# A change to a kernel

A Trainium2 kernel in raw Bass. Each change is traced through the code before it is run; then its result is given, and at the end why.

## The inputs

From the reference program:

~~~python
D_MODEL = 1024
BATCH = 1
SEQ = 512
DEPTH = 2
HEAD_DIM = 64
FOX_HEADS = (3 * D_MODEL) // (8 * HEAD_DIM)
FOX_WIDTH = FOX_HEADS * HEAD_DIM
DIFF_QK_DIM = 32
DIFF_V_DIM = 2 * DIFF_QK_DIM
DIFF_HEADS = D_MODEL // (4 * DIFF_V_DIM)
DIFF_WIDTH = DIFF_HEADS * DIFF_V_DIM
SGU_HEAD_DIM = 64
SGU_WIDTH = D_MODEL - FOX_WIDTH - DIFF_WIDTH
SGU_HEADS = SGU_WIDTH // SGU_HEAD_DIM
CHUNK = 128
Q_BLOCK = 128
IN_COLS = 3 * FOX_WIDTH + FOX_HEADS + 3 * DIFF_WIDTH + 2 * SGU_WIDTH
D_FF = 2816
ALPHA = (2 * DEPTH) ** 0.25
BETA = (8 * DEPTH) ** -0.25
LN_EPS = 1e-5
NEG_INF = -1e30
kernel_name = 'hybrid_fox_diff_sgu_macaron_deepnorm'
_drawn_inputs = setup_inputs
def setup_inputs(seed: int = 0) -> dict:
    key = jax.random.key(seed)
    ks = jax.random.split(key, 32)
    L, D, F = DEPTH, D_MODEL, D_FF
    def nrm(k, shape, scale):
        return jax.random.normal(k, shape, jnp.float32) * scale
    def gain(k, shape):
        return 1.0 + nrm(k, shape, 0.02)
    return {
        'x': nrm(ks[0], (BATCH, SEQ, D), 1.0),
        'ffn_a_w_gate': nrm(ks[1], (L, D, F), D ** -0.5),
        'ffn_a_w_up': nrm(ks[2], (L, D, F), D ** -0.5),
        'ffn_a_w_down': nrm(ks[3], (L, F, D), BETA * F ** -0.5),
        'norm_a_g': gain(ks[4], (L, D)),
        'norm_a_b': nrm(ks[5], (L, D), 0.02),
        'w_in': nrm(ks[6], (L, D, IN_COLS), D ** -0.5),
        'fox_f_bias': jax.random.uniform(ks[7], (L, FOX_HEADS), jnp.float32, 1.0, 4.0),
        'diff_lambda_q1': nrm(ks[8], (L, DIFF_QK_DIM), 0.1),
        'diff_lambda_k1': nrm(ks[9], (L, DIFF_QK_DIM), 0.1),
        'diff_lambda_q2': nrm(ks[10], (L, DIFF_QK_DIM), 0.1),
        'diff_lambda_k2': nrm(ks[11], (L, DIFF_QK_DIM), 0.1),
        'diff_norm_g': gain(ks[12], (L, DIFF_WIDTH)),
        'sgu_norm_g': gain(ks[13], (L, SGU_WIDTH)),
        'sgu_norm_b': nrm(ks[14], (L, SGU_WIDTH), 0.02),
        'sgu_w_s': nrm(ks[15], (L, SGU_HEADS, CHUNK, CHUNK), CHUNK ** -0.5),
        'sgu_b_s': 1.0 + nrm(ks[16], (L, SGU_HEADS, CHUNK), 0.1),
        'w_out': nrm(ks[17], (L, D, D), BETA * D ** -0.5),
        'norm_m_g': gain(ks[18], (L, D)),
        'norm_m_b': nrm(ks[19], (L, D), 0.02),
        'ffn_b_w_gate': nrm(ks[20], (L, D, F), D ** -0.5),
        'ffn_b_w_up': nrm(ks[21], (L, D, F), D ** -0.5),
        'ffn_b_w_down': nrm(ks[22], (L, F, D), BETA * F ** -0.5),
        'norm_b_g': gain(ks[23], (L, D)),
        'norm_b_b': nrm(ks[24], (L, D), 0.02),
    }
def setup_inputs(seed=0):
    import zlib
    import numpy as np
    out = dict(_drawn_inputs(seed))
    spreads = {}
    factors = {'diff_lambda_q1': 2.923,
     'diff_lambda_k1': 7.174,
     'diff_lambda_q2': 3.924,
     'diff_lambda_k2': 3.282,
     'diff_norm_g': 22.378,
     'sgu_norm_g': 32.903,
     'sgu_norm_b': 33.629,
     'sgu_b_s': 2.892}
    for name, (base, spread) in spreads.items():
        noise = np.random.default_rng([zlib.crc32(name.encode()), seed]).standard_normal(out[name].shape)
        drawn = base * np.exp(spread * noise) if base else spread * noise
        out[name] = __import__('jax').numpy.asarray(drawn.astype(out[name].dtype))
    for name, factor in factors.items():
        out[name] = (out[name] * factor).astype(out[name].dtype)
    return out
~~~

## The kernel

This version passes the check below. Parts that the changes do not touch are left out, as marked.

~~~python
from contextlib import ExitStack
import math
import numpy as np
import concourse.bass as bass
from concourse import mybir
ALU = mybir.AluOpType
ACT = mybir.ActivationFunctionType
F32 = mybir.dt.float32
F32R = mybir.dt.float32r
AX = mybir.AxisListType
P = 128
L = 2
D = 1024
S = 512
F = 2816
NT = S // P
NC = D // P
NPAIR = F // P // 2
HD = 64
FOX_H, DIFF_H, SGU_H = 6, 4, 6
FOX_W, DIFF_W, SGU_W = FOX_H * HD, DIFF_H * HD, SGU_H * HD
MIX = DIFF_W + 2 * SGU_W + FOX_H
FOX_P, DIFF_P = FOX_H // 2, DIFF_H // 2
# ... lines 24 to 29 left out
C_DQ = C_FF + FOX_H
C_DK, C_DV, C_Z = C_DQ + DIFF_W, C_DQ + 2 * DIFF_W, C_DQ + 3 * DIFF_W
NAT_COLS = [[(C_Z + SGU_W, SGU_W), (C_FF, FOX_H), (C_FV, 122)],
# ... lines 33 to 35 left out
NAT_N = [sum(n for _, n in cols) for cols in NAT_COLS]
F_AT = SGU_W
V_PARTS = [(SGU_W + FOX_H, 0, 122), (SGU_W, 122, 128), (0, 250, 390)]
# ... lines 39 to 41 left out
BODIES = FOX_P + DIFF_P
A_FFN, A_NAT, A_QK, A_WO, A_FFN2, A_ALL = (int(x) for x in np.cumsum([0, NPAIR, NPROJ, BODIES, 1, NPAIR]))
# ... lines 44 to 47 left out
PLAIN = 1
SEVENS = NPAIR - PLAIN
Y_WO, Y_FFN2, Y_ALL = PLAIN, PLAIN + 1, 2 * PLAIN + 1
STEPS = 2 * NT
FILL = 3
A_NATS = [A_NAT, A_NAT + 2, A_NAT + 3]
A_QKS = [A_NAT + 1] + [A_QK + b for b in range(1, BODIES)]
# ... lines 55 to 57 left out
PAIRS = [FOX_P + DIFF_AT.index(b) if b in DIFF_AT else b // 2 for b in range(BODIES)]
ALL = BODIES * STEPS
RMS_AT = {2: (2, 3, 4, 6), 4: (2, 3, 4, 5)}
ROWS = 32
STACK = 3 * ROWS + 1
# ... lines 63 to 68 stand in the diff
HALF = S // 2
OUT_BANKS = [(0, 1, 2, 3), (4, 5, 6, 7)]
OUT_DVE, OUT_ACT = (0, 2), (1, 3)
SEVEN = [("A11", "B11"), ("S3", "T3"), ("S1", "T1"), ("S2", "T2"), ("A12", "B21"), ("A22", "T4"), ("S4", "B22")]
A_AT = {k: i for i, k in enumerate(("A11", "S3", "S1", "S2", "A12", "A22", "S4"))}
S_AT = {k: i for i, k in enumerate(("S3", "S4", "S1", "S2"))}
B_AT = {k: i for i, k in enumerate(("T1", "B11", "B21", "B22"))}
T_AT = {k: i for i, k in enumerate(("T2", "T3", "T4"))}
# ... lines 77 to 79 left out
def build(nc, x_in, a_w, b_w, d_w, gb_row, gb_col, mix_row, mix_col, ws_in, lamv, out):
    ctx = ExitStack()
    with ctx:
        def sb(name, shape, dt=F32):
            return ctx.enter_context(nc.sbuf_tensor(name, shape, dt))
        def sem(name):
            return ctx.enter_context(nc.semaphore(name))
        stacks = nc.dram_tensor("stacks", [BODIES, 2, STACK, 4, S], F32, kind="Internal").ap()
        psum = ctx.enter_context(nc.psum_tensor("psum", [P, 8, 512], F32))
        bank = [psum[:, i, :] for i in range(8)]
# ... lines 90 to 92 left out
        xhi = sb("xhi", [P, NC, S], F32R)
        xlo = sb("xlo", [P, NC, S], F32R)
# ... lines 95 to 98 left out
        vals = sb("vals", [P, NT, FOX_W + DIFF_W])
        thi = sb("thi", [P, 3 * 512], F32R)
        gbr = sb("gbr", [P, 2, D])
        gbc = sb("gbc", [P, 2, NC])
        mix = sb("mix", [P, MIX + NT * 2 * HD])
        mixc = sb("mixc", [P, SGU_H])
# ... lines 105 to 111 stand in the diff
        free = sb("free", [P, 8])
        ahead = sb("ahead", [P, 16])
        eps = sb("eps", [P, 1])
        qscale = sb("qscale", [P, BODIES])
        half = sb("half", [P, 4 * DIFF_H])
        brow = sb("brow", [P, S], F32R)
# ... lines 118 to 127 left out
        grs = sb("grs", [P, NT])
        flog = sb("flog", [P, NT, FOX_H])
        fneg = sb("fneg", [P, NT, FOX_H])
# ... lines 131 to 136 stand in the diff
        wlam = sb("wlam", [P, STEPS])
        lamp = sb("lamp", [P, L, 2, 2, 32])
        lams = sb("lams", [P, L, 2])
        lame = sb("lame", [P, L, 2])
        nlam = sb("nlam", [P, L])
        olam = sb("olam", [P, L])
        ilam = sb("ilam", [P, L])
# ... lines 144 to 173 left out
        y_done = sem("y_done")
        y_free = sem("y_free")
# ... lines 176 to 200 left out
        f_ok = sem("f_ok")
        fneg_ok = sem("fneg_ok")
# ... lines 203 to 208 stand in the diff
        b0_hi = sem("b0_hi")
        zo_ok = sem("zo_ok")
# ... lines 211 to 229 left out
        qk_ok = sem("qk_ok")
# ... lines 231 to 241 left out
        yt_ok = sem("yt_ok")
# ... lines 243 to 277 left out
        sum_q = {k: nat[:, i, :].rearrange("p (a n) -> p a n", a=2) for i, k in enumerate((0, 2, 3, 1))}
        silu = {"A": s32[:, 0, :], "B": s32[:, 1, :]}
        h32 = {"A": s32[:, 2, :], "B": s32[:, 3, :]}
        hhi = {"A": hl[:, 0, :], "B": hl[:, 2, :]}
# ... lines 282 to 287 stand in the diff
        stack = [w_[:, :].rearrange("p (t n) -> p t n", t=4) for w_ in (whi["D"], wlo["D"])]
        diff_g = mixr[:, 0:DIFF_W]
# ... lines 290 to 298 left out
        def is_diff(G):
            return G // STEPS in DIFF_AT
        def count(l, G, m):
            if m == 0:
                return l * ALL + G + 1
            return l * DIFF_P * STEPS + sum(is_diff(g) for g in range(G + 1))
        block = ctx.enter_context(nc.Block())
        @block.sync
        def _(sp):
            w_in_dram = {"A": a_w, "B": b_w, "D": d_w}
            def fill(s, n):
                if s == "A" and isinstance(n, int) and n == 0:
                    for h, half_landed in enumerate((a0_landed, landed["A"])):
# ... lines 312 to 338 left out
            sp.dma_start(lamp[:, :, :, :, :], lamv.broadcast_to([P, L, 2, 2, 32])).then_inc(lam_landed, 16)
# ... lines 340 to 344 left out
            for l in range(L):
                fill("B", l * B_ALL)
                fill("D", l * D_ALL)
                if l == 0:
                    sp.wait_ge(pos_ok, 1 + DIFF_H)
                    for b in range(BODIES):
                        for h in range(2):
                            sp.dma_start(stacks[b, h, STACK - 1:STACK, 0:2, :],
                                         vals[0:1, 0:2, 0:S]).then_inc(rows_put, 16)
# ... lines 354 to 368 left out
                def put(b, tile, order, put_ok):
                    for s in range(4):
                        for j, part in enumerate(order):
                            sp.dma_start(stacks[b, s // 2, j * ROWS:(j + 1) * ROWS, tile + s % 2, :],
                                         part[s * ROWS:(s + 1) * ROWS, :].bitcast(F32)).then_inc(put_ok, 16)
                def put_query(b):
                    hi, lo = stage(b)[0:2]
                    sp.wait_ge(qk_ok, (l * BODIES + b) * 2 + 1)
                    put(b, 0, (hi, hi, lo), q_put)
                def put_key(b):
                    hi, lo = stage(b)[2:4]
                    sp.wait_ge(qk_ok, (l * BODIES + b) * 2 + 2)
# ... lines 381 to 396 left out
                fill("A", l * A_ALL + A_QK + 2)
                for b in range(1, BODIES):
                    put_query(b)
                    put_key(b)
                    fill("A", l * A_ALL + A_QK + b + 2)
                    if b == 2:
                        fill("B", l * B_ALL + B_WO + 1)
                fill("D", l * D_ALL + D_FFN2)
                fill("B", l * B_ALL + B_FFN2)
# ... lines 406 to 409 left out
            for i in range(NT):
# ... lines 411 to 415 left out
                sp.dma_start(out[:, c, HALF:S], out_half[1][:, c, :]).then_inc(out_done, 16)
            sp.wait_ge(out_done, 16 * (2 + NT))
        @block.gpsimd
        def _(pool):
            g = nc.gpsimd
            n = 0
            def done(ins):
                nonlocal n
                n += 1
                ins.then_inc(const_ok, 1)
            g.memset(ident[:, :], 0.0).then_inc(ident_ok, 1)
            pool.wait_ge(ident_ok, 1)
# ... lines 428 to 434 stand in the diff
            done(g.memset(alpha[:, :], ALPHA))
            done(g.memset(eps[:, :], EPS))
            done(g.memset(mone[:, :], -1.0))
            done(g.memset(vals[0:1, 0:2, 0:S], -1.0))
            done(g.memset(mv[:, :, :], 0.0))
            g.memset(rstd[:, :], 1.0).then_inc(rstd_ok, NT)
            g.memset(nmr[:, :], 0.0).then_inc(nmr_ok, NT)
            for l in range(L):
                done(g.memset(olam[:, l:l + 1], 1.0 - LAM_INIT[l]))
                done(g.memset(ilam[:, l:l + 1], LAM_INIT[l]))
            for p in range(BODIES):
                done(g.memset(qscale[:, p:p + 1], (HD // 2) ** -0.5 if p in DIFF_AT else HD ** -0.5))
# ... lines 447 to 453 stand in the diff
                   allow_small_or_imprecise_dtypes=True).then_inc(pos_ok, 1)
            assert n == CONSTS
            pool.wait_ge(pos_ok, 1)
            for h in range(DIFF_H):
                pool.wait_ge(pos_ok, 1 + h)
                g.tensor_tensor(brow[32 * h:32 * h + 1, :], pos, slopes[64:65, h:h + 1].broadcast_to([1, S]),
# ... lines 460 to 503 left out
            for l in range(L):
# ... lines 505 to 514 left out
                def half_lo(s, h, ready, n, lo_done):
                    pool.wait_ge(ready, n)
                    c = slice(h * D, h * D + D)
                    g.tensor_tensor(wlo[s][:, c], raw[s][:, c], whi[s][:, c].bitcast(F32), ALU.subtract).then_inc(lo_done, 1)
                def query_half(b):
                    half_lo("A", 0, qw_hi_ok, l * BODIES + b, qw_ok)
                def key_half(b):
                    half_lo("A", 1, hi_ok["A"], l * A_ALL + A_QK + b + 1, lo_ok["A"])
                def load_stack(b, h):
# ... lines 524 to 529 left out
                    else:
                        pool.wait_ge(y_done, (l * Y_ALL + Y_WO) * 8 + AHEAD)
# ... lines 532 to 538 left out
                pool.wait_ge(c_put, 16 * 2 * FOX_H * (l + 1))
# ... lines 540 to 545 left out
                for h, lo_done in enumerate((None, lo_ok["B"])):
                    pool.wait_ge(hi_ok["B"], l * B_ALL + B_WO + 1)
                    c = slice(h * D, h * D + D)
                    ins = g.tensor_tensor(wlo["B"][:, c], raw["B"][:, c], whi["B"][:, c].bitcast(F32), ALU.subtract)
# ... lines 550 to 567 left out
                g.tensor_tensor(wlo["A"][:, :], raw["A"][:, :], whi["A"][:, :].bitcast(F32),
                                ALU.subtract).then_inc(lo_ok["A"], 1)
# ... lines 570 to 574 left out
        def _(act):
            a = nc.scalar
            def split(s, n):
                act.wait_ge(landed[s], n * 16 + 16)
                a.activation(whi[s][:, :], raw[s][:, :], ACT.Copy).then_inc(hi_ok[s], 1)
            def split_half(n, h, step):
# ... lines 581 to 583 left out
                a.activation(whi["A"][:, t], raw["A"][:, t], ACT.Copy).then_inc(step, 1)
            def first_tile(h):
# ... lines 586 to 591 left out
                a.activation(a0_half(whi["A"][:, :], h), a0_half(raw["A"][:, :], h), ACT.Copy).then_inc(ready, 1)
# ... lines 593 to 613 left out
            def ffn(l, f):
                turn_z(3 * l + 2 * f, l * B_ALL + f * B_FFN2, l * Y_ALL + f * Y_FFN2)
                if (l, f) == (0, 0):
                    act.wait_ge(landed["B"], 16)
                    a.activation(a0_half(whi["B"][:, :], 0), a0_half(raw["B"][:, :], 0), ACT.Copy).then_inc(b0_hi, 1)
                    a.activation(a0_half(whi["B"][:, :], 1), a0_half(raw["B"][:, :], 1), ACT.Copy).then_inc(hi_ok["B"], 1)
# ... lines 620 to 622 left out
                    for w in range(2):
                        a.activation(gbr[:, w, :], gbr[:, w, :], ACT.Copy, scale=ALPHA).then_inc(rs_step, 1)
                def last_pair():
# ... lines 626 to 633 left out
                    a.activation(hhi["A"], h32["A"], ACT.Copy).then_inc(hhi_ok["A"], 1)
# ... lines 635 to 638 left out
                    for h in range(2):
                        act.wait_ge(h32_ok["B"], it * 2 + h + 1 + AHEAD)
                        a.activation(hhi["B"][:, h * 256:h * 256 + 256], h32["B"][:, h * 256:h * 256 + 256],
                                     ACT.Copy).then_inc(hhi_ok["B"], 1)
                def gather(n, k):
# ... lines 644 to 646 left out
                    a.activation(sum_q[k], psum[:, 4 + k % 2 * 2:6 + k % 2 * 2, :], ACT.Copy, scale=0.5).then_inc(m_free, 1)
                def seven(i, begin=False):
# ... lines 649 to 654 left out
                    a.activation(hi7[:, A_AT["A11"], :], h32["A"][:, 0:HALF], ACT.Copy).then_inc(a1_hi, 1)
                    act.wait_ge(s3_ok, n + 1)
                    a.activation(hi7[:, A_AT["S3"], :], sums[:, S_AT["S3"], :], ACT.Copy).then_inc(a1_hi, 1)
# ... lines 658 to 660 left out
                    a.activation(thi[:, :], tsum, ACT.Copy).then_inc(thi_ok, 1)
# ... lines 662 to 666 left out
                    a.activation(hi7[:, A_AT["A12"]:A_AT["A22"] + 1, :],
                                 h32["B"].rearrange("p (a n) -> p a n", a=2), ACT.Copy).then_inc(a2_hi, 1)
                    act.wait_ge(s12_ok, 2 * n + 2)
                    a.activation(hi7[:, A_AT["S1"]:A_AT["S2"] + 1, :],
                                 sums[:, S_AT["S1"]:S_AT["S2"] + 1, :], ACT.Copy).then_inc(s12_hi, 1)
                    act.wait_ge(s4_ok, n + 1)
                    a.activation(hi7[:, A_AT["S4"], :], sums[:, S_AT["S4"], :], ACT.Copy).then_inc(s4_hi, 1)
# ... lines 674 to 688 left out
            for l in range(L):
                ffn(l, 0)
                turn_z(3 * l + 1, l * B_ALL + B_NAT, l * Y_ALL + Y_WO)
                def query(b):
                    act.wait_ge(q_done, l * BODIES + b + 1)
                    if b:
                        act.wait_ge(q_put, 16 * 12 * (l * BODIES + b))
                    a.activation(stage(b)[0], bank[6][:, :], ACT.Copy, scale=qscale[:, b:b + 1]).then_inc(qhi_ok, 1)
                def key(b):
                    act.wait_ge(used["A"], l * AU_ALL + A_QKS[b] + 1)
                    if b:
                        act.wait_ge(k_put, 16 * 12 * (l * BODIES + b))
                    a.activation(stage(b)[2], bank[7][:, :], ACT.Copy).then_inc(khi_ok, 1)
                def query_half(b):
                    if b > 1:
                        act.wait_ge(q_done, l * BODIES + b)
                    split_half(l * A_ALL + A_QK + b, 0, qw_hi_ok)
                def key_half(b):
                    if b > 1:
                        act.wait_ge(used["A"], l * AU_ALL + A_QK + b)
                    split_half(l * A_ALL + A_QK + b, 1, hi_ok["A"])
                act.wait_ge(used["A"], l * AU_ALL + A_NATS[0] + 1)
                split("A", l * A_ALL + A_QKS[0])
                for j in range(NPROJ):
                    lo, at, n_ = V_PARTS[j]
                    if j == NPROJ - 1:
                        act.wait_ge(used["A"], l * AU_ALL + A_NATS[j] + 1)
                        query_half(1)
                        key_half(1)
# ... lines 718 to 726 left out
                    for t in range(NT):
# ... lines 728 to 730 left out
                        elif j == 1:
                            a.activation(nat[:, t, Y_SGU:Y_SGU + SGU_W], src[:, 0:SGU_W], ACT.Gelu_apprx_tanh)
                        a.activation(vals[:, t, at:at + n_], src[:, lo:lo + n_], ACT.Copy).then_inc(nat_free["AAB"[j]], 1)
                    if j == 0:
                        act.wait_ge(y_done, (l * Y_ALL + Y_WO) * 8 + AHEAD)
# ... lines 736 to 738 left out
                        key(0)
                        act.wait_ge(fneg_ok, l + 1)
# ... lines 741 to 746 stand in the diff
                    for m in range(2 if is_diff(G) else 1):
                        act.wait_ge(max_ok[m], count(l, G, m))
# ... lines 749 to 754 left out
                def p_out(G):
# ... lines 756 to 758 left out
                    a.activation(pt[G % 2][:, 0:w], bank[4 + G % 2][:, 0:w], ACT.Copy).then_inc(p_ok, 1)
                def y_hi(i):
                    act.wait_ge(yt_done, l * NC + i + 1)
                    c = (EARLY + LATE)[i][0]
                    b = 6 + i % 2 if i < len(EARLY) else 1 + 2 * (i % 2)
                    a.activation(xhi[:, c, :], bank[b][:, :], ACT.Copy).then_inc(ythi_ok, 1)
                def wo_half(s, n, h):
                    act.wait_ge(landed[s], n * 16 + 16)
                    c = slice(h * D, h * D + D)
                    ins = a.activation(whi[s][:, c], raw[s][:, c], ACT.Copy)
# ... lines 769 to 774 left out
                for w in range(2):
                    a.activation(gbr[:, w, :], gbr[:, w, :], ACT.Copy, scale=ALPHA).then_inc(rs_step, 1)
                query(1)
                query_half(2)
# ... lines 779 to 795 stand in the diff
                        if k in (NT, NT + 1):
                            act.wait_ge(s_done[0], count(l, ALL - STEPS + NT - 1, 0))
# ... lines 798 to 802 left out
                y_hi(NC - 1)
# ... lines 804 to 813 left out
            act.wait_ge(gbc_landed, 16 * 3 * L + 16)
            for i in range(NT):
                turned_back(0, i)
            for i in OUT_ACT:
                turned_back(1, i)
# ... lines 819 to 824 stand in the diff
                for (shi, slo), (mhi, mlo) in pairs:
                    for a_, b_ in ((shi, mhi), (shi, mlo), (slo, mhi)):
                        k += 1
                        ins = t_.matmul(out_, a_, b_, start=(start and k == 1), stop=(stop and k == n), skip_group_check=check)
# ... lines 829 to 831 left out
            def x(c, lo=0, n=S):
                return xhi[:, c, lo:lo + n], xlo[:, c, lo:lo + n]
            def turn_z(q, h, y):
                src = res if (q, h) == (0, 1) else nat
                for t in range(2):
                    if (q, h) == (0, 1):
                        pe.wait_ge(x2_landed, 16)
                    elif h == 0:
                        pe.wait_ge(za_ok, 3 * q + t + 1)
                    elif t == 0:
# ... lines 842 to 844 left out
                    for i in range(NT):
                        b = HALF_BANKS[h][i]
                        if t == 0 and (b >= 6 or h == 0 and b >= 4):
                            pe.wait_ge(y_free, y * 8 + b - 3)
                        elif t == 0 and h == 1:
                            pe.wait_ge(x32_ok, q * 2 * NC + 2 * i + 2)
                        for c in (2 * i, 2 * i + 1):
                            lo = (c % 2) * HALF + t * P
                            ins = t_.transpose(bank[b][:, lo:lo + P], src[:, 2 * h + t, c * P:c * P + P], ident[:, :])
# ... lines 854 to 872 left out
            def outputs(y, parts, only):
                def part(o, n):
                    stat, slot, off, _ = parts[n]
                    t, hf = divmod(o, 2)
                    if n == 0:
                        pe.wait_ge(y_free, y * 8 + o + 1)
# ... lines 879 to 925 left out
            def late_output(l, o, n):
                t, hf = divmod(o, 2)
                c, s, off = LATE[n]
                if n == 0:
                    pe.wait_ge(y_free, (l * Y_ALL + Y_WO) * 8 + o + 1)
# ... lines 931 to 940 left out
            def late_weights(l, n):
                pe.wait_ge(yt_ok, l * NC + len(EARLY) + n + 1)
# ... lines 943 to 952 left out
            def ffn(l, f):
# ... lines 954 to 975 left out
                pe.wait_ge(y_free, (l * Y_ALL + f * Y_FFN2) * 8 + 4)
# ... lines 977 to 982 left out
            def project(l, b):
                n = l * A_ALL + A_QKS[b]
                for g in range(2):
                    if g == 0 and b:
                        pe.wait_ge(qw_ok, l * BODIES + b)
                    else:
                        pe.wait_ge(lo_ok["A"], n + 1 + AHEAD)
                    if b:
                        pe.wait_ge(qk_ok, (l * BODIES + b - 1) * 2 + g + 1)
                    k = 0
                    for c in range(NC):
                        (shi, slo), (mhi, mlo) = w("A", (g * NC + c) * P, P), x(c)
                        for a_, b_ in ((shi, mhi), (shi, mlo), (slo, mhi)):
                            k += 1
                            ins = t_.matmul(bank[6 + g][:, :], a_, b_, start=(k == 1), stop=(k == 3 * NC))
                            if k == 3 * NC:
                                ins.then_inc(*((used["A"], 1) if g else (q_done, 1)))
                            if k % FILL == 0:
                                yield
            def turn_y(l, i):
                c = (EARLY + LATE)[i][0]
                if i < len(EARLY):
                    b = 6 + i % 2
                else:
                    b = 1 + 2 * (i % 2)
                    if i < len(EARLY) + 2:
                        pe.wait_ge(mixp_ok, (l + 1) * DIFF_P * STEPS)
                if i % len(EARLY) >= 2:
                    pe.wait_ge(yt_ok, l * NC + i - 1)
                if c < FOX_P:
                    pe.wait_ge(o_ok, l * ALL + (PAIRS.index(c) + 1) * STEPS + AHEAD)
                elif c < FOX_P + DIFF_P:
                    pe.wait_ge(y_ok, l * DIFF_P + c - FOX_P + 1 + AHEAD)
                for t in range(NT):
                    ins = t_.transpose(bank[b][:, t * P:t * P + P], nat[:, t, c * P:c * P + P], ident[:, :])
                ins.then_inc(yt_done, 1)
            def early_output(l, u, n):
                t, hf = divmod(u, 2)
# ... lines 1021 to 1026 stand in the diff
                    ins.then_inc(wo_done, 1)
                if u == 7 and n == 1:
# ... lines 1029 to 1047 stand in the diff
                    hh, t = divmod(k, NT)
                    n_ = (t + 1) * P
                    tile = stack[hh]
                    if t == 0:
                        pe.wait_ge(stacked[hh], 32 * (l * BODIES + b + 1))
                    maps = 2 if is_diff(G) else 1
                    for m in range(maps):
# ... lines 1055 to 1057 left out
                        for n in (range(2) if maps == 1 else (m,)):
                            t_.matmul(bank[i][:, 0:n_], tile[0:STACK, n, t * P:t * P + P], tile[0:STACK, 2 + n, 0:n_],
                                      start=(n == 0 or maps == 2), stop=False)
                        t_.matmul(bank[i][:, t * P:n_], identr[:, :], maskr[:, :], start=False, stop=True).then_inc(s_done[m], 1)
                def turn_p(G):
# ... lines 1063 to 1067 left out
                    for e in range(G % NT + 1):
                        ins = t_.transpose(bank[4 + G % 2][:, e * P:e * P + P], s32[:, 2 * (G % 2), e * P:e * P + P], ident[:, :])
                    ins.then_inc(pt_done, 1)
                def values(G):
                    b, k = divmod(G, STEPS)
# ... lines 1073 to 1075 left out
                    for e in range(t + 1):
                        ins = t_.matmul(bank[4 + G % 2][:, 0:HD], pt[G % 2][:, e * P:e * P + P], vals[:, e, vc:vc + HD],
                                        start=(e == 0), stop=(e == t))
                    ins.then_inc(pv_done, 1)
                for G in range(ALL):
                    b, k = divmod(G, STEPS)
# ... lines 1082 to 1120 left out
            for l in range(L):
                ffn(l, 0)
                def natural(j, halved=False):
# ... lines 1124 to 1140 left out
                    if halved:
                        first(3 * l + 1, l * Y_ALL + Y_WO, n_a, lambda h, c: half_group("A", h, c),
# ... lines 1143 to 1148 left out
                    if j == 2:
                        pe.wait_ge(nat_free["B"], l * NT + AHEAD)
                        pe.wait_ge(qk_ok, l * BODIES * 2 + 2)
# ... lines 1152 to 1154 left out
                    for i, c in enumerate(order):
# ... lines 1156 to 1159 left out
                        ins = chunk(i, c)
                        if c == max(order, key=lambda c_: (c_ < KHALF, order.index(c_))):
                            ins.then_inc(used["A"], 1)
# ... lines 1163 to 1172 stand in the diff
                    pass
                natural(1)
                natural(2)
# ... lines 1176 to 1178 left out
                for h in range(SGU_H):
                    o = bank[1 + h // 2][:, (h % 2) * 256:(h % 2) * 256 + 256].rearrange("p (c n) -> p c n", c=NT)
                    ins = t_.matmul(o, wsr[:, h * P:h * P + P], nat[:, :, h * HD:h * HD + HD], start=True, stop=True)
# ... lines 1182 to 1184 left out
                for _ in project(l, 1):
                    pass
                pe.wait_ge(sgu_out, l * SGU_H + SGU_H)
                pe.wait_ge(c_ok, l + 1)
# ... lines 1189 to 1194 stand in the diff
                    pe.wait_ge(zo_ok, t + 1)
                if (h, t) == (1, 0):
                    pe.wait_ge(y_free, L * Y_ALL * 8 + 4)
                for i in range(NT):
                    for k in range(2):
                        c = 2 * i + k
                        ins = t_.transpose(bank[OUT_BANKS[h][i]][:, k * HALF + t * P:k * HALF + t * P + P],
                                           nat[:, 2 * h + t, c * P:c * P + P], ident[:, :])
# ... lines 1203 to 1208 left out
        def _(dve):
            v = nc.vector
            def f32(ap):
                return ap.bitcast(F32)
            def split(s, n):
                dve.wait_ge(hi_ok[s], n + 1)
                v.tensor_tensor(wlo[s][:, :], raw[s][:, :], f32(whi[s][:, :]), ALU.subtract).then_inc(lo_ok[s], 1)
            def first_tile(h):
# ... lines 1217 to 1222 left out
                v.tensor_tensor(a0_half(wlo["A"][:, :], h), a0_half(raw["A"][:, :], h), f32(a0_half(whi["A"][:, :], h)),
                                ALU.subtract).then_inc(ready, 1)
            def half_chunk(q, h, c):
# ... lines 1226 to 1230 left out
                def lo():
                    dve.wait_ge(xhi_ok, n)
                    v.tensor_tensor(xlo[:, c - 1, t], x32[c - 1], f32(xhi[:, c - 1, t]), ALU.subtract).then_inc(x_ok, 1)
# ... lines 1234 to 1242 left out
            def last_tile(q):
                last = NT - 1
                v.tensor_scalar(nat[:, last, :], res[:, last, :], mv[:, last, 0:1], rstd[:, last:last + 1],
                                ALU.subtract, ALU.mult).then_inc(zd_ok, 1)
            def turn(q, b_fill, begun):
# ... lines 1248 to 1255 left out
                if q == 0:
# ... lines 1257 to 1260 left out
                    v.tensor_tensor(a0_half(wlo["B"][:, :], 1), a0_half(raw["B"][:, :], 1), f32(a0_half(whi["B"][:, :], 1)),
                                    ALU.subtract).then_inc(lo_ok["B"], 1)
# ... lines 1263 to 1273 left out
            def last_outputs(l, j, y, scale):
                q = 3 * l + j
                dve.wait_ge(y_free, y * 8 + 4)
                def stats(o):
                    t, hf = divmod(o, 2)
                    dve.wait_ge(y_free, y * 8 + 4 + o + 1)
# ... lines 1280 to 1289 left out
                ends = (l, j) == (L - 1, 2)
# ... lines 1291 to 1307 left out
                    stats(7)
            def ffn(l, f):
# ... lines 1310 to 1315 stand in the diff
                    i = NPAIR - 1
                    it = l * 2 * NPAIR + f * NPAIR + i
# ... lines 1318 to 1323 left out
                    v.tensor_tensor(hlo["A"], h32["A"], f32(hhi["A"]), ALU.subtract).then_inc(h_ok["A"], 1)
# ... lines 1325 to 1329 left out
                    for h in range(2):
                        t = slice(h * 256, h * 256 + 256)
                        dve.wait_ge(hhi_ok["B"], n * 2 + h + 1 + AHEAD)
                        v.tensor_tensor(hlo["B"][:, t], h32["B"][:, t], f32(hhi["B"][:, t]), ALU.subtract).then_inc(h_ok["B"], 1)
# ... lines 1334 to 1345 left out
                def weight_sums(n, d, k):
                    b12, b11, b21, b22 = (raw["D"][:, i * 512:i * 512 + 512] for i in range(4))
                    t2, t3, t4 = (tsum[:, i * 512:i * 512 + 512] for i in range(3))
                    if k == 0:
                        dve.wait_ge(landed["D"], d * 16 + 16)
                        v.tensor_tensor(t3, b22, b12, ALU.subtract).then_inc(t_ok, 1)
                        v.tensor_tensor(b12, b12, b11, ALU.subtract).then_inc(t_ok, 1)
                    else:
                        dve.wait_ge(t_ok, 4 * n + 2)
                        v.tensor_tensor(t2, b22, b12, ALU.subtract).then_inc(t_ok, 1)
                        dve.wait_ge(t_ok, 4 * n + 3)
                        v.tensor_tensor(t4, t2, b21, ALU.subtract).then_inc(t_ok, 1)
# ... lines 1358 to 1388 left out
                def seven(i, begin=False, more=True):
# ... lines 1390 to 1400 left out
                    v.tensor_tensor(s3, a11, a21, ALU.subtract).then_inc(s3_ok, 1)
# ... lines 1402 to 1412 left out
                    v.tensor_tensor(tlo, tsum, f32(thi[:, :]), ALU.subtract).then_inc(tlo_ok, 1)
# ... lines 1414 to 1420 left out
                    v.tensor_tensor(s2, s1, a11, ALU.subtract).then_inc(s12_ok, 1)
                    dve.wait_ge(s12_ok, 2 * n + 2)
                    v.tensor_tensor(s4, a12, s2, ALU.subtract).then_inc(s4_ok, 1)
# ... lines 1424 to 1469 left out
            for b in range(4):
                v.memset(free[0:1, b:b + 1], 0.0).then_inc(y_free, 1)
# ... lines 1472 to 1482 left out
            v.tensor_tensor(nlam[:, :], lame[:, :, 1], lame[:, :, 0], ALU.subtract).then_inc(lam_step, 1)
            dve.wait_ge(lam_step, 3)
            dve.wait_ge(const_ok, CONSTS)
            v.tensor_tensor(nlam[:, :], nlam[:, :], ilam[:, :], ALU.subtract).then_inc(lam_step, 1)
            first_tile(0)
            dve.wait_ge(lam_step, 4)
            for l in range(L):
# ... lines 1490 to 1496 left out
                def query(b):
                    dve.wait_ge(qhi_ok, l * BODIES + b + 1)
                    v.scalar_tensor_tensor(out=stage(b)[1], in0=bank[6][:, :], scalar=qscale[:, b:b + 1],
                                           in1=f32(stage(b)[0]), op0=ALU.mult, op1=ALU.subtract).then_inc(qk_ok, 1)
                def key(b):
                    dve.wait_ge(khi_ok, l * BODIES + b + 1)
                    v.tensor_tensor(stage(b)[3], bank[7][:, :], f32(stage(b)[2]), ALU.subtract).then_inc(qk_ok, 1)
                for t in range(NT):
                    dve.wait_ge(nat_free["A"], l * 2 * NT + t + 1 + AHEAD)
                    v.tensor_tensor(flog[:, t, :], bank[t + NAT_BANK[0]][:, F_AT:F_AT + FOX_H], f_bias, ALU.add).then_inc(f_ok, 1)
# ... lines 1507 to 1517 left out
                split("A", l * A_ALL + A_NATS[1])
                key(0)
# ... lines 1520 to 1525 stand in the diff
                                    ALU.subtract, ALU.mult).then_inc(gn_ok, 1)
                for t in range(NT):
# ... lines 1528 to 1533 left out
                v.tensor_tensor(brow[32:32 + FOX_H, :], bank[4][0:FOX_H, :], f32(brow[0:FOX_H, :]),
                                ALU.subtract).then_inc(c_ok, 1)
# ... lines 1536 to 1544 left out
                def y_lo(i):
                    dve.wait_ge(ythi_ok, l * NC + i + 1)
                    c = (EARLY + LATE)[i][0]
                    b = 6 + i % 2 if i < len(EARLY) else 1 + 2 * (i % 2)
                    v.tensor_tensor(xlo[:, c, :], bank[b][:, :], f32(xhi[:, c, :]), ALU.subtract).then_inc(yt_ok, 1)
# ... lines 1550 to 1554 left out
                def rms(p, stage):
# ... lines 1556 to 1558 left out
                    if stage == 0:
                        dve.wait_ge(o_ok, l * ALL + (DIFF_AT[p] + 1) * STEPS + AHEAD)
# ... lines 1561 to 1572 left out
                    else:
                        dve.wait_ge(dgs_ok, l + 1)
                        for t in range(NT):
                            dve.wait_ge(dn_ok, pair * NT + t + 1)
                            ins = v.tensor_tensor(yd[:, t, :], yd[:, t, :], diff_g[:, p * 2 * HD:(p + 1) * 2 * HD], ALU.mult)
# ... lines 1578 to 1585 left out
                def inverse(G):
                    dve.wait_ge(exp_ok[0], count(l, G, 0))
                    i = 2 * (G % 2)
                    v.reciprocal(rinv[:, G % STEPS, 0:1], rsum[:, i:i + 1]).then_inc(rinv_ok, 1)
                def mix(G):
                    i = 2 * (G % 2)
                    j = G % STEPS
# ... lines 1593 to 1602 left out
                def output(G):
                    b, j = divmod(G, STEPS)
# ... lines 1605 to 1610 left out
                    v.tensor_scalar(o, b_[:, 0:HD], rinv[:, j, 0:1], None, ALU.mult).then_inc(o_ok, 1)
                query(1)
                dve.wait_ge(nlam1_ok, l + 1)
# ... lines 1614 to 1620 stand in the diff
                    if G and not is_diff(G - 1):
                        inverse(G - 1)
                    if G >= 2:
                        output(G - 2)
                    if is_diff(G):
                        mix(G)
                    if k == 0 and b + 1 < BODIES:
# ... lines 1628 to 1636 stand in the diff
                        rms(DIFF_AT.index(b - 1), RMS_AT[b].index(k))
                inverse(ALL - 1)
                output(ALL - 2)
# ... lines 1640 to 1642 left out
                y_lo(NC - 1)
                dve.wait_ge(wo_free, l * 8 + 8)
                last_outputs(l, 1, l * Y_ALL + Y_WO, 1.0)
                ffn(l, 1)
            for t in (2, 3):
                dve.wait_ge(rstd_ok, NT * 3 * L + t + 1)
                v.tensor_scalar(nat[:, t, :], res[:, t, :], mv[:, t, 0:1], rstd[:, t:t + 1],
                                ALU.subtract, ALU.mult).then_inc(zo_ok, 1)
            dve.wait_ge(gbc_landed, 16 * 3 * L + 16)
# ... lines 1652 to 1657 left out
CONSTS = 8 + 2 * L + BODIES + DIFF_H + 2
# ... lines 1659 to 1717 left out
~~~

## The check

Each version is built for the chip and then run in the instruction-level simulator with its race detector on. The run must end, and the outputs must be finite and agree with the reference within bounds. A version can fail by a data race, a semaphore race, a deadlock, NaN or inf, wrong values, a read of memory that it has not written, or a refusal by the build. The simulator fills memory that was never written with NaN and refuses most reads of bytes that still belong to an earlier tile. The race detector takes semaphore waits and drains, with what follows from them, as order. Queue order serves between TensorE's matmuls and transposes, except in the row-tile case below; on another engine it does not order a compute instruction's write after an earlier compute instruction's read, whatever the distance. It also counts as data races, when nothing orders them, two engines on one PSUM bank and 32-partition quadrant, reads included; two matmuls from different row tiles of one tiling mode into one bank and quadrant; and two Pool instructions in which different Q7 cores both read or both write the same 16 partitions, the cores being counted from each operand's start partition. A wait on an engine's compute instruction covers its earlier compute instructions. Most reads of SBUF or PSUM bytes last written under another tensor's name are refused, padding included.

## Change 1, to the kernel above

~~~diff
--- before.py
+++ after.py
@@ -63,6 +63,7 @@
 EARLY = [(7, "B", 0), (0, "B", D), (5, "A", 0), (6, "A", D)]
 LATE = [(3, "D", 0), (1, "D", D), (4, "B", 0), (2, "B", D)]
 EARLY_BODY = 3
+EARLY_TURNS = [0, 1, 1, 2]
 WHOLE = 6
 LATE_TURNS = {1: 4, 2: 5, STEPS - 1: 6}
 LATE_BANK = [0, 2, 6, 7, 4, 5, 6, 7]
@@ -105,7 +106,7 @@
         ident = sb("ident", [P, P])
         identr = sb("identr", [P, P], F32R)
         maskr = sb("maskr", [P, P], F32R)
-        since = sb("since", [P, 7 * P])
+        since = sb("since", [P, 7 * P], F32R)
         slopes = sb("slopes", [P, DIFF_H])
         alpha = sb("alpha", [P, 1])
         idle = sb("idle", [P, 10])
@@ -131,6 +132,8 @@
         fexp = sb("fexp", [P, NT, FOX_H])
         fln = sb("fln", [P, NT, FOX_H])
         lf = sb("lf", [P, NT, FOX_H])
+        lfhi = sb("lfhi", [P, NT, FOX_H], F32R)
+        lflo = sb("lflo", [P, NT, FOX_H], F32R)
         negm = sb("negm", [P, 4])
         rsum = sb("rsum", [P, 4])
         rinv = sb("rinv", [P, STEPS, 2])
@@ -203,6 +206,8 @@
         fexp_ok = sem("fexp_ok")
         fln_ok = sem("fln_ok")
         lf_ok = sem("lf_ok")
+        lfhi_ok = sem("lfhi_ok")
+        lflo_ok = sem("lflo_ok")
         a0_landed = sem("a0_landed")
         a0_hi = sem("a0_hi")
         a0_lo = sem("a0_lo")
@@ -282,6 +287,7 @@
         hlo = {"A": hl[:, 1, :], "B": hl[:, 3, :]}
         qhi, qlo, khi, klo = (hl[:, i, :] for i in range(4))
         pt = [s32[:, 1, :], s32[:, 3, :]]
+        steps = vals[:, 2:4, :].rearrange("p a n -> p (a n)")[:, 0:7 * P]
         pos = res[64:65, 0, 0:S]
         mask = res[:, 1, 0:P]
         stages = [[wlo["D"][:, i * S:(i + 1) * S] for i in range(4)], [qhi, qlo, khi, klo]]
@@ -428,7 +434,7 @@
             g.affine_select(out=ident[:, :], in_=ident[:, :], compare_op=ALU.not_equal, fill=1.0, base=0,
                             pattern=[[-1, P]], channel_multiplier=1).then_inc(ident_ok, 1)
             done(g.memset(mask, 0.0))
-            done(g.memset(since[:, :], 1.0))
+            done(g.memset(steps, 1.0))
             for h in range(DIFF_H):
                 done(g.memset(slopes[:, h:h + 1], -SLOPES[h]))
             done(g.memset(half[:, :], -0.5))
@@ -447,7 +453,7 @@
             pool.wait_ge(const_ok, n)
             done(g.affine_select(out=mask, in_=mask, compare_op=ALU.is_ge, fill=NEG, base=0,
                                  pattern=[[-1, P]], channel_multiplier=1))
-            done(g.affine_select(out=since[:, :], in_=since[:, :], compare_op=ALU.is_ge, fill=0.0, base=-3 * P,
+            done(g.affine_select(out=steps, in_=steps, compare_op=ALU.is_ge, fill=0.0, base=-3 * P,
                                  pattern=[[1, 7 * P]], channel_multiplier=-1))
             pool.wait_ge(const_ok, n)
             g.iota(pos, pattern=[[1, S]], base=0, channel_multiplier=0,
@@ -741,6 +747,8 @@
                         a.activation(fexp[:, :, :], fneg[:, :, :], ACT.Exp).then_inc(fexp_ok, 1)
                         act.wait_ge(fexp_ok, l + 1)
                         a.activation(fln[:, :, :], fexp[:, :, :], ACT.Ln, bias=1.0).then_inc(fln_ok, 1)
+                        act.wait_ge(lf_ok, l + 1)
+                        a.activation(lfhi[:, :, :], lf[:, :, :], ACT.Copy).then_inc(lfhi_ok, 1)
                         act.wait_ge(cum_done, l + 1)
                         a.activation(brow[0:FOX_H, :], bank[4][0:FOX_H, :], ACT.Copy).then_inc(chi_ok, 1)
                 def exp(G):
@@ -779,17 +787,23 @@
                 for G in range(ALL):
                     b, k = divmod(G, STEPS)
                     exp(G)
+                    if b == EARLY_BODY and k == 0:
+                        y_hi(0)
                     if G:
                         p_out(G - 1)
                     if k == 0 and b + 1 < BODIES:
                         key(b + 1)
-                        key_half(b + 2)
+                        if b < EARLY_BODY:
+                            key_half(b + 2)
                     if k == NT and b < EARLY_BODY:
                         query(b + 2)
                         query_half(b + 3)
-                    if b == EARLY_BODY and k < 2:
-                        y_hi(2 * k)
-                        y_hi(2 * k + 1)
+                    if b == EARLY_BODY and k == 1:
+                        y_hi(1)
+                        y_hi(2)
+                        key_half(b + 2)
+                    if b == EARLY_BODY and k == 2:
+                        y_hi(3)
                     if b == BODIES - 1:
                         if k in LATE_TURNS:
                             y_hi(LATE_TURNS[k])
@@ -819,6 +833,9 @@
         @block.tensor
         def _(pe):
             t_ = nc.tensor
+            def idle_products(n):
+                for _ in range(n):
+                    t_.transpose(bank[4][:, 0:P], ident[:, :], ident[:, :])
             def product(out_, pairs, start=True, stop=True, check=False):
                 n = 3 * len(pairs)
                 k = 0
@@ -1021,6 +1038,8 @@
                 c, s, off = EARLY[n]
                 if n == 0 and u >= 2:
                     pe.wait_ge(wo_free, l * 8 + u - 1)
+                elif n == 0:
+                    pe.wait_ge(yt_ok, l * NC + 3 + u)
                 ins = product(bank[6 + u % 2][:, :], [(x(c, t * P, P), w(s, off + hf * 512, 512))],
                               start=(n == 0), stop=(n == len(EARLY) - 1))
                 if n == len(EARLY) - 1:
@@ -1029,19 +1048,26 @@
                     ins.then_inc(wo_b_done, 1)
             def early(l):
                 pe.wait_ge(qk_ok, (l + 1) * BODIES * 2 - 1)
-                for i in range(len(EARLY)):
-                    if i == 1:
-                        pe.wait_ge(qk_ok, (l + 1) * BODIES * 2)
-                    turn_y(l, i)
-                    yield
-                pe.wait_ge(yt_ok, l * NC + len(EARLY))
+                turn_y(l, 0)
+                yield
+                yield
+                pe.wait_ge(qk_ok, (l + 1) * BODIES * 2)
+                turn_y(l, 1)
+                turn_y(l, 2)
+                yield
+                yield
+                turn_y(l, 3)
+                yield
                 pe.wait_ge(lo_ok["B"], l * B_ALL + B_WO + 1 + AHEAD)
                 for u in range(8):
                     for n in range(len(EARLY) if u < WHOLE else 2):
+                        if u == 0:
+                            pe.wait_ge(yt_ok, l * NC + n + 1)
                         if n == 2:
                             pe.wait_ge(lo_ok["A"], l * A_ALL + A_WO + 1 + AHEAD)
                         early_output(l, u, n)
-                        yield
+                        if (u, n) != (4, 0):
+                            yield
             def heads(l):
                 def scores(G):
                     b, k = divmod(G, STEPS)
@@ -1163,10 +1189,11 @@
                         elif c == NC - 1:
                             ins.then_inc(used["B"], 1)
                 def cumulate():
-                    pe.wait_ge(lf_ok, l + 1)
+                    pe.wait_ge(lflo_ok, l + 1)
                     for b in range(NT):
-                        ins = t_.matmul(bank[4][0:FOX_H, :], lf[:, b, :], since[:, (3 - b) * P:(3 - b) * P + S],
-                                        start=(b == 0), stop=(b == NT - 1))
+                        for n, part in enumerate((lfhi, lflo)):
+                            ins = t_.matmul(bank[4][0:FOX_H, :], part[:, b, :], since[:, (3 - b) * P:(3 - b) * P + S],
+                                            start=(b == 0 and n == 0), stop=(b == NT - 1 and n == 1))
                     ins.then_inc(cum_done, 1)
                 natural(0, True)
                 for _ in project(l, 0):
@@ -1189,6 +1216,8 @@
                 heads(l)
                 ffn(l, 1)
             def turn_out(h, t):
+                if (h, t) == (1, 0):
+                    idle_products(18)
                 if h == 0:
                     pe.wait_ge(za_ok, 3 * 3 * L + t + 1)
                 else:
@@ -1310,6 +1339,7 @@
                 turn(3 * l + 2 * f, l * B_ALL + f * B_FFN2, 4 if l + f else 0)
                 if (l, f) == (0, 0):
                     v.tensor_copy(maskr[:, :], mask)
+                    v.tensor_copy(since[:, :], steps)
                     v.tensor_copy(identr[:, :], ident[:, :])
                     dve.wait_ge(pos_ok, 1 + DIFF_H)
                 def last_pair():
@@ -1520,6 +1550,8 @@
                 dve.wait_ge(fln_ok, l + 1)
                 v.scalar_tensor_tensor(out=lf[:, :, :], in0=flog[:, :, :], scalar=0.0, in1=fln[:, :, :],
                                        op0=ALU.min, op1=ALU.subtract).then_inc(lf_ok, 1)
+                dve.wait_ge(lfhi_ok, l + 1)
+                v.tensor_tensor(lflo[:, :, :], lf[:, :, :], f32(lfhi[:, :, :]), ALU.subtract).then_inc(lflo_ok, 1)
                 dve.wait_ge(grs_ok, l + 1)
                 for t in range(NT):
                     v.tensor_scalar(nat[:, t, 0:SGU_W], nat[:, t, 0:SGU_W], gmv[:, t, 0:1], grs[:, t:t + 1],
@@ -1614,7 +1646,7 @@
                 wait_here(5)
                 for G in range(ALL):
                     b, k = divmod(G, STEPS)
-                    adds = G - EARLY_BODY * STEPS - NT
+                    adds = G - EARLY_BODY * STEPS - NT - 1
                     if adds >= 0 and adds % 2 == 0 and adds // 2 < WHOLE:
                         early_add(adds // 2)
                     row_max(G)
@@ -1628,9 +1660,9 @@
                         key(b + 1)
                     if k == NT and b < EARLY_BODY:
                         query(b + 2)
-                    if b == EARLY_BODY and k < 2:
-                        y_lo(2 * k)
-                        y_lo(2 * k + 1)
+                    for i in range(len(EARLY)):
+                        if b == EARLY_BODY and k == EARLY_TURNS[i]:
+                            y_lo(i)
                     if b == BODIES - 1 and k in LATE_TURNS:
                         y_lo(LATE_TURNS[k])
                     if b in RMS_AT and k in RMS_AT[b]:
~~~

### Trace

1. Hunks, in the diff's order.
- `EARLY_TURNS = [0, 1, 1, 2]`: steps at which DVE runs `y_lo(0..3)`.
- `since` becomes F32R, same size. New `lfhi`, `lflo` [P, 4, 6] F32R, 96 bytes each per partition. New semaphores `lfhi_ok`, `lflo_ok`.
- `steps`: an fp32 view of `vals[:, 2:4, :]`, 896 columns. Pool memsets and selects `steps` in place of `since`.
- ACT: `lfhi` copy after `lf_ok`; `y_hi(0)` before `p_out(G - 1)`; `y_hi(1)`, `y_hi(2)` and `key_half(5)` at k = 1; `y_hi(3)` at k = 2.
- PE: `idle_products` on bank 4; new `yt_ok` waits in `early_output` and `early`; new yields; `cumulate` uses two parts and waits on `lflo_ok`; 18 idle transposes at the top of `turn_out(1, 0)`.
- DVE: copy of `steps` into `since`; `lflo`; `adds` one step later; `y_lo` spread by `EARLY_TURNS`.

2. `steps`. `vals` is [P, 4, 640], so rows 2 and 3 give 1280 contiguous columns, and 896 fit. The other early use of `vals` is `vals[0:1, 0:2, 0:S]`, in rows 0 and 1, so there is no overlap. Pool does memset, then `pool.wait_ge(const_ok, n)`, then the select, all over the same 128 partitions. The count of `done` calls is unchanged, so `assert n == CONSTS` still holds.

3. Does DVE copy `steps` after the select? The preamble has `dve.wait_ge(const_ok, CONSTS)` before layer 0, and the select is one of the counted instructions. Does ACT overwrite rows 2 and 3 too soon? Its `vals[:, t, at:at+n_]` copies follow the natural products of layer 0, which need activations that DVE finishes in `turn(1, ...)`, queued after this copy. A wait on a later DVE instruction covers it. Both accesses carry the name `vals`.

4. `cumulate`. ACT: `act.wait_ge(lf_ok, l + 1)`, `lfhi`, `lfhi_ok`. DVE: `dve.wait_ge(lfhi_ok, l + 1)`, `lflo`, `lflo_ok`. PE waits `lflo_ok`, which covers DVE's earlier copy into `since`. DVE's read of its own `lf` is ordered through ACT and back. ACT's wait needs only DVE's `lf`, which needs `fln_ok`, issued just before on ACT: no cycle. Eight matmuls run; start is true only at b = 0, n = 0 and stop only at b = 3, n = 1. The Trainium skill on PSUM says the first matmul of a group clears the bits and the rest add, which is this pattern. All operands are F32R in SBUF, the output has 6 partitions and 512 columns, one bank. Zeros and ones are exact, and hi plus lo keep the precision.

5. Layer 1 rewrites. ACT writes `lfhi` after `lf_ok` reaches 2, which covers DVE's layer 0 read; ACT itself passed `cum_done` 1. DVE rewrites `lflo` after its own layer 0 `brow` subtraction, which needed `chi_ok`, hence `cum_done`. DVE rewrites `lf` after having waited `lfhi_ok` 1. All closed.

6. `early` by pulls. Old yields: 4 + 24 + 4 = 32. New: five before the products, then 28 - 1 = 27, again 32. The filler loop is left out; 16 yields of `project` over an eight-step body suggest two pulls per step. On that pace: k = 0 turn 0; k = 1 turns 1 and 2; k = 2 turn 3 and product (0,0). ACT's `y_hi` at k = 0, 1, 1, 2 and DVE's `EARLY_TURNS` match.

7. Banks 6 and 7. Turn 0 goes to bank 6 after `qk_ok` 9 (query 4 read); turn 1 to bank 7 after 10 (key 4 read). Turn 2 reuses bank 6: `pe.wait_ge(yt_ok, l * NC + i - 1)` is 1, so `y_lo(0)` is done, which waited on `y_hi(0)`. Turn 3 waits 2. Product u = 0 in bank 6 waits 3, after `y_lo(2)`; u = 1 in bank 7 waits 4. For u = 0 the operand wait is n + 1, and `EARLY[n]` is the chunk of turn n. The block's removed wait for 4 is thus replaced in full.

8. `y_hi(0)` now stands before ACT's `key(4)`, which carried the `used["A"]` wait. Can it write `xhi[:, 7]` while `project(4)` still reads it? It waits `yt_done`, from a transpose queued on PE. Pace: `query(4)` is read at body 2, k = 4 and `key(4)` at body 3, k = 0, so `project(4)` ends with body 2, before the first pull of `early`. The transposes follow those matmuls, and the Trainium skill says matmuls complete in program order. Ordered.

9. Can `y_hi(0)` ahead of `p_out(23)` deadlock? Only if PE issues `values(23)`, which needs `p_out(23)`, before turn 0. That PE order is left out. ACT's own placement, after `exp(24)`, presumes that turn 0 comes first. Turn 0 needs only `qk_ok` 9, given during body 2. Not settled by printed lines, no contrary line either.

10. `adds`. u = 0 ends at pull 9, step 4; its add is at step 5. u = 4 runs (4,0) and (4,1) in pull 22, ends at pull 24, step 11; add at 13. u = 5 ends at pull 28, step 13; add at 15, the last step, so all six adds run. Waits: (2,0) is pull 14, step 6, needing add 0 at step 5. (7,0) is pull 31, step 15, needing `wo_free` l*8 + 6, add 5, at the start of DVE step 15. Before that DVE finishes step 14, including `output(36)`, which needs `values(36)`; a PE loop that lags by two has issued it by step 14. Tight, but no printed cycle.

11. `key_half(5)` one step later. The wait at `n == 2`, pull 8, step 3, needs its low half; ACT issues `key_half(5)` at step 1. No loop.

12. `idle_products(18)` writes bank 4 before both `zo_ok` and `y_free >= 52`. Is output 4 still in bank 4? `y_free` counts place output o in bank 4 + o % 4, and output 4 is released at 49. Before (1, 0), if PE runs the turns in order, `turn_out(0, 1)` has waited `za_ok` for tile 1. Tile 1's statistics need `stats(3)` on DVE. The trailing `stats(7)` suggests each `stats` lags one add, so `stats(3)` comes after the read of output 4 and the wait covers it. The loop in lines 1280 to 1307 is left out, so this is inference. Later real transposes into bank 4 come after `y_free` 52 on the same queue, and overwrite. The operand `ident` is fp32 and long written.

13. Space grows by 192 bytes; the total cannot be formed here.

14. No certain fault appears. The riskiest access is the idle transposes into bank 4, closed by `pe.wait_ge(za_ok, 3 * 3 * L + t + 1)` at t = 1 if DVE reads output 4 before finishing tile 1's statistics; otherwise a PSUM race. Second is a deadlock through `y_hi(0)` before `p_out(23)`. The forecast is that the version passes.

Verdict before the run: it passes the check (chance of passing: 70 in 100).

### Result

The version failed with a data race.

~~~text
PsumBankConflict: PSUM bank conflict (core 0): PE WRITE(psum) and the earlier DVE READ(psum) both use PSUM bank 4, partitions 0-31, and nothing orders them: the earlier instruction is DVE instruction #2045 and engine PE is only synchronized with DVE instructions through #2044.
Prior Instruction I-10571 : DVE TensorScalarPtr wait:S[y_done]>=46 out=[dt.float32@res_set+2048:[[4096, 128], [1, 512]]] in=[dt.float32@psum_set+2048:[[4096, 128], [1, 512]], 0.5, dt.float32@res_set+2048:[[4096, 128], [1, 512]]] op0=AluOpType.mult reverse0=False op1=AluOpType.add reverse1=False apply_transpose=False is_tensor_scalar_addr=False is_scalar_tensor_tensor=True is_tensor_tensor_scan=False negate_second_output=False  update:S[y_free]++1
Current Instruction I-7690 :  PE Matmult out=[dt.float32@psum_set+2048:[[4096, 128], [1, 128]]] in=[dt.float32@ident_set:[[128, 128], [1, 128]], dt.float32@ident_set:[[128, 128], [1, 128]]] start_tensor_calc=True stop_tensor_calc=True is_transpose=True tile_size=(128, 128) tile_position=(0, 0) 
~~~

## Trying a fix

The message sets an identity transpose of `idle_products(18)`, a PE write to bank 4, against DVE instruction #2045; PE is ordered only through #2044. Counted in elements, `psum_set+2048` is bank 4 and `res_set+2048` is tile 2's first half, so #2045 adds output 4 of the last FFN. Step 12 put that read before tile 1's statistics and took the `za_ok` wait as cover; the run shows it does not. The change set the transposes ahead of `zo_ok` and of `y_free` at 52. With y = 5, `stats` waits for 5 * 8 + 4 + o + 1, so output 4's release is 49, or `L * Y_ALL * 8 + 1`. The repair needs that wait before the one call of `idle_products`; waiting for 52 there would order it too, but would also hold the transposes for outputs 5 to 7.

~~~diff
--- before.py
+++ after.py
@@ -1218,4 +1218,5 @@
             def turn_out(h, t):
                 if (h, t) == (1, 0):
+                    pe.wait_ge(y_free, L * Y_ALL * 8 + 1)
                     idle_products(18)
                 if h == 0:
~~~

The instruction that reads bank 4 is itself the 49th increment of `y_free`, and all increments come from DVE, so the new wait orders the read before every idle transpose. It is weaker than the wait for 52 in the same `turn_out(1, 0)`, so it adds no deadlock. No space or semaphore is added. What remains is a second fault hidden behind this one, such as the order around `y_hi(0)` or a late value error. Chance of passing: 88 in 100.

The patched version passed the check.

The run bears out the cause: the wait for 49 orders output 4's read before the idle transposes, and no second fault showed; the patched version was not run on a chip. The patch cures the fault. It gives up only a start of the idle transposes before that read, and keeps all 18. The forecast's "all increments come from DVE" rests partly on left-out lines. Moving the wait for 52 above the call would also order them.

## Why change 1 failed

The check's rule decides: a PE write and a DVE read on one PSUM bank and quadrant need an order, even where the write is filler that nobody reads. The Trainium skill on PSUM states the same hazard.

Before the change, `pe.wait_ge(y_free, L * Y_ALL * 8 + 4)` preceded this turn's first write to the bank. The printed `pe.wait_ge(y_free, y * 8 + o + 1)` of `outputs` asks for at most 48 in the last set, one short.

A chip would be exposed too: overlap raises `PSUM_COLLISION` and spoils reads, and an early write destroys the first 128 columns of output 4.

The trace in hindsight. Step 12 asked the right question and closed it wrongly. It took `pe.wait_ge(za_ok, 3 * 3 * L + t + 1)` at t = 1 as cover, guessing from "The trailing `stats(7)`" that `stats(3)` follows the read of output 4. Whether the assumed order of the turns or the assumed place of `stats(3)` was wrong lies in lines left out.

The printed code gave the warning: `idle_products(18)` stood above the wait for 52, in the failing version the only printed wait in `turn_out` that names the release of these banks. With no printed line ordering the read before `za_ok`, the place should have stayed an open race instead of supporting a pass.

Step 14 repeated the guess as the closing line, though it did name a PSUM race there as the chief risk. Its second suspicion, a deadlock through `y_hi(0)` before `p_out(23)`, was no fault: the patched version keeps that order and passed.

To carry over. When filler TensorE work is added before a kernel's turn, check that the wait freeing its PSUM bank stands above the filler as well as above the real writes. A semaphore for other data covers the bank's last reader only if the code shows that reader ordered before the signal, either earlier on the signalling engine with the signal on a compute instruction, or through a chain of waits or drains.
